# A change to a kernel

A Trainium2 kernel in Tile. Each change is traced through the code before it is run; then its result is given, and at the end why.

## The inputs

From the reference program:

~~~python
D_MODEL = 1024
BATCH = 1
SEQ = 256
DEPTH = 2
POOL_WINDOWS = (2, 4, 8, 16)
N_POOL_GROUPS = len(POOL_WINDOWS)
POOL_WIDTH = D_MODEL // 2
POOL_GROUP = POOL_WIDTH // N_POOL_GROUPS
RET_HEADS = 4
RET_QK_DIM = 64
RET_V_DIM = 128
RET_WIDTH = RET_HEADS * RET_V_DIM
RET_CHUNK = 128
ROPE_BASE = 10000.0
AB_SPLITS = (POOL_WIDTH,
             POOL_WIDTH + RET_HEADS * RET_QK_DIM,
             POOL_WIDTH + 2 * RET_HEADS * RET_QK_DIM,
             POOL_WIDTH + 2 * RET_HEADS * RET_QK_DIM + RET_WIDTH)
AB_IN = POOL_WIDTH + 2 * RET_HEADS * RET_QK_DIM + 2 * RET_WIDTH
AB_OUT_IN = POOL_WIDTH + RET_WIDTH
HGRN_HEADS = 8
HGRN_EXPAND = 128
HGRN_FDIM = HGRN_HEADS * HGRN_EXPAND
HGRN_V_DIM = D_MODEL // HGRN_HEADS
HGRN_CHUNK = 32
C_SPLITS = (HGRN_FDIM, 2 * HGRN_FDIM, 2 * HGRN_FDIM + D_MODEL)
C_IN = 2 * HGRN_FDIM + 2 * D_MODEL
PEER_HEADS = 8
PEER_NKEYS = 128
PEER_EXPERTS = PEER_NKEYS * PEER_NKEYS
PEER_KEY_DIM = 256
PEER_HALF = PEER_KEY_DIM // 2
def setup_inputs(seed=0):
    out = dict(first_inputs(seed))
    for name, value in second_inputs(seed + 1).items():
        if name != "x":
            out[name + "_2"] = value
    return out
def setup_inputs(seed=0):
    import zlib
    import numpy as np
    out = dict(_drawn_inputs(seed))
    spreads = {}
    factors = {'pool_scale': 3.537,
     'ret_norm_g': 3.624,
     'hgrn_norm_g': 4.124,
     'rw_w2_2': 64.0,
     'rw_a0_2': 10.189,
     'rw_k_k_2': 55.206,
     'rw_gn_b_2': 35.241,
     'mla_g_qa_2': 6.234,
     'mla_g_kva_2': 4.417,
     'g_ple_2': 85.418,
     'rw_a2_2': 2.828,
     'rw_k_a_2': 5.958,
     'rw_gn_w_2': 6.972,
     'g_ffn_2': 3.335}
    for name, (base, spread) in spreads.items():
        noise = np.random.default_rng([zlib.crc32(name.encode()), seed]).standard_normal(out[name].shape)
        drawn = base * np.exp(spread * noise) if base else spread * noise
        out[name] = jnp.asarray(drawn.astype(out[name].dtype))
    for name, factor in factors.items():
        out[name] = (out[name] * factor).astype(out[name].dtype)
    return out
~~~

## The kernel

This version passes the check below. Parts that the changes do not touch are left out, as marked.

~~~python
import math
import numpy as np
from contextlib import ExitStack
import concourse.bass as bass
import concourse.bacc as bacc
import concourse.tile as tile
from concourse import mybir
from concourse.bass_utils import run_bass_kernel_spmd
import concourse._compat as _compat
def _quiet(msg, *args, **kwargs):
    pass
_compat.warn_once_per_call_stack = _quiet
# ... lines 13 to 22 left out
PSUM = bass.MemoryType.PSUM
T, D = 256, 1024
# ... lines 25 to 28 left out
class Kern:
    def __init__(self, tc, ctx):
        self.tc, self.nc, self.ctx = tc, tc.nc, ctx
        nc = self.nc
        self.const = ctx.enter_context(tc.tile_pool(name="const", bufs=1))
        self.pers = ctx.enter_context(tc.tile_pool(name="pers", bufs=1))
        self.strm = ctx.enter_context(tc.tile_pool(name="strm", bufs=1))
        self.dram = ctx.enter_context(tc.tile_pool(name="hdram", bufs=1, space=bass.MemoryType.DRAM))
        self.ps = ctx.enter_context(tc.tile_pool(name="ps", bufs=1, space=PSUM))
        c = self.const
# ... lines 39 to 54 left out
        self.eps["pi/2"] = t
    stop = None
    def start(self, I):
        nc = self.nc
        self.lnc = self.const.tile([128, 4, 2, 8], F32, name="lnc")
# ... lines 60 to 65 stand in the diff
        for i in range(4):
            self.put(x, 2 * i, 2, raw[:, i * 512:i * 512 + 512])
        return x
    def bank(self, tag, dt=F32, n=512):
        return self.ps.tile([128, n], dt, name="ps_" + tag, tag=tag, bufs={"a": 4, "b": 2, "c": 2}[tag])
    def load(self, src, n=2048):
        raw = self.strm.tile([128, 2048], F32, name="raw", tag="raw", bufs=2)[:, :n]
        self.nc.sync.dma_start(raw, src)
        return raw
    def split(self, raw, lo="v"):
        n = raw.shape[-1]
        hi = self.strm.tile([128, 1024], F32R, name="whi", tag="whi", bufs=4)[:, :n]
        low = self.strm.tile([128, 1024], F32R, name="wlo", tag="wlo", bufs=4)[:, :n]
        self.nc.scalar.copy(hi, raw)
        eng = self.nc.vector if lo == "v" else self.nc.gpsimd
        eng.tensor_tensor(low, raw, hi.bitcast(F32), op=ALU.subtract)
        return hi, low
    def mm3(self, out, whi, wlo, xhi, xlo, start, stop):
        mm = self.nc.tensor.matmul
        mm(out, whi, xhi, start=start, stop=False, skip_group_check=True)
        mm(out, whi, xlo, start=False, stop=False, skip_group_check=True)
        mm(out, wlo, xhi, start=False, stop=stop, skip_group_check=True)
    def fm(self, out, w, x):
        (whi, wlo), (xhi, xlo) = w, x
        for c in range(8):
            s = slice(c * 128, c * 128 + 128)
# ... lines 92 to 96 left out
    def put(self, dst, c, n, src, scale=None, tmp=None):
        nc = self.nc
        hi, lo = (d[:, c:c + n].rearrange("p c t -> p (c t)") for d in dst)
        if scale is not None:
            nc.scalar.activation(tmp, src, AF.Copy, scale=scale)
            src = tmp
        nc.scalar.copy(hi, src)
        nc.vector.tensor_tensor(lo, src, hi.bitcast(F32), op=ALU.subtract)
    def transposed(self, src, dst, c0=0, n=8):
        for c2 in range(0, n, 2):
# ... lines 107 to 113 left out
    def transposed_tb(self, half, src, dst, tb, g, b=None):
        nc = self.nc
        ts = slice(tb * 128, tb * 128 + 128)
# ... lines 117 to 147 left out
    def row(self, pool, src, n, name, tag=None, bufs=1):
# ... lines 149 to 151 left out
    def rstd(self, v, eps, scale=1.0):
        self.nc.scalar.activation(v, v, AF.Sqrt, bias=self.eps[eps], scale=scale)
        self.nc.vector.reciprocal(v, v)
    def rows(self, half, g, name):
# ... lines 156 to 164 left out
        for tb in range(2):
# ... lines 166 to 174 left out
    def store_h(self, tb, h, owed=None):
# ... lines 176 to 180 left out
    def scaled(self, dst, src, scale, bias=None):
# ... lines 182 to 189 left out
    def layernorm(self, half, h, acc, W, layer, k, then=None):
# ... lines 191 to 194 left out
        for tb in range(2):
# ... lines 196 to 230 left out
    def mixer_ab(self, x, W):
        nc = self.nc
        sub, add, mul = ALU.subtract, ALU.add, ALU.mult
        with ExitStack() as st:
            mx = st.enter_context(self.tc.tile_pool(name="mab", bufs=1))
# ... lines 236 to 252 left out
            R = []
            for n, nm in ((0, "qr"), (1, "kr")):
# ... lines 255 to 258 left out
                nc.vector.tensor_tensor(a, p, cos.unsqueeze(1).to_broadcast([128, 2, 256]), op=mul)
                nc.vector.tensor_tensor(b, p, sin.unsqueeze(1).to_broadcast([128, 2, 256]), op=mul)
                nc.vector.tensor_tensor(r[:, 0], a[:, 0], b[:, 1], op=sub)
                nc.vector.tensor_tensor(r[:, 1], a[:, 1], b[:, 0], op=add)
                R.append(r)
            qr, kr = R
            pv = [self.bank("a") for _ in range(2)]
            self.tm(pv, W["ab_tm"][0:2], x)
            v = mx.tile([128, 2, 512], F32, name="v")
            for tb in range(2):
                nc.scalar.copy(v[:, tb], pv[tb])
            pgt = [self.bank("a") for _ in range(2)]
            self.tm(pgt, W["ab_tm"][2:4], x)
            gs = mx.tile([128, 2, 512], F32, name="gs")
            for tb in range(2):
                nc.scalar.activation(gs[:, tb], pgt[tb], AF.Silu)
                nc.gpsimd.tensor_tensor(gs[:, tb], gs[:, tb], ng, op=mul)
            P0 = mx.tile([128, 4, 256], F32, name="P0")
# ... lines 277 to 287 stand in the diff
            for tb in range(2):
                po = self.bank("a")
                for h in range(4):
                    o, vs = po[:, h * 128:h * 128 + 128], slice(h * 128, h * 128 + 128)
# ... lines 292 to 296 left out
                for h in range(4):
                    nc.vector.bn_stats(s6[:, h], po[:, h * 128:h * 128 + 128])
                    nc.vector.bn_aggr(mv[:, h], s6[:, h])
                self.rstd(mv[:, :, 1], 1e-5)
                for h in range(4):
                    nc.vector.tensor_scalar(yb[:, tb, h * 128:h * 128 + 128], po[:, h * 128:h * 128 + 128],
# ... lines 303 to 307 left out
            for i in range(2):
                nc.scalar.copy(up[:, 2 * i:2 * i + 2, 16:272], pair(2 + i).rearrange("p (a t) -> p a t", a=2))
            sm = mx.tile([128, 2, 272], F32, name="sm")
            pp = mx.tile([128, 4, 256], F32, name="pp")
            for gi in range(4):
                src, lo, w = up[:, gi], 0, 1
                for k in range(gi + 1):
                    lo += w
                    dst = sm[:, k % 2]
                    nc.vector.tensor_tensor(dst[:, lo:272], src[:, lo:272], src[:, lo - w:272 - w], op=add)
                    src, w = dst, 2 * w
                nc.vector.tensor_tensor(pp[:, gi], src[:, 16:272], inv[:, gi], op=mul)
# ... lines 320 to 329 left out
    def mixer_c(self, x, W):
        nc = self.nc
        sub, add, mul = ALU.subtract, ALU.add, ALU.mult
        with ExitStack() as st:
            mx = st.enter_context(self.tc.tile_pool(name="mc", bufs=1))
# ... lines 335 to 354 left out
            P = mx.tile([128, 4, 4, 128], F32, name="P")
# ... lines 356 to 374 left out
            lf = big("lf")
            nc.scalar.activation(flat(lf), flat(f), AF.Ln)
# ... lines 377 to 379 left out
            nc.vector.tensor_tensor_scan(flat(b), keep.rearrange("p h c s -> p (h c s)"), flat(lf), 0.0,
# ... lines 381 to 384 left out
            nc.scalar.activation(dec.rearrange("p h c -> p (h c)").unsqueeze(2), last, AF.Exp)
            eb = big("lf")
            nc.vector.tensor_tensor(ch(eb), last.to_broadcast([128, 64, 32]), ch(b), op=sub)
            nc.scalar.activation(flat(eb), flat(eb), AF.Exp)
            ko = big("ko")
            nc.vector.tensor_tensor(flat(ko), flat(eb), flat(k), op=mul)
            en = big("lf")
            nc.scalar.activation(flat(en), flat(b), AF.Exp, scale=-1.0)
            ki = big("ki")
            nc.vector.tensor_tensor(flat(ki), flat(en), flat(k), op=mul)
            nc.scalar.activation(flat(b), flat(b), AF.Exp)
            qi = big("qi")
            for i in range(4):
# ... lines 398 to 419 stand in the diff
                        for h in range(4):
                            H = hh * 4 + h
                            nc.vector.scalar_tensor_tensor(Sn[:, H], S[c][:, H], dec[:, H, c:c + 1],
                                                           p[:, h * 128:h * 128 + 128], op0=mul, op1=add)
                S.append(Sn)
            for d in range(2):
                pv = [self.bank("a") for _ in range(2)]
                self.tm(pv, W["c_tm"][4 + 2 * d:6 + 2 * d], x)
                for tb in range(2):
                    s = slice(d * 512, d * 512 + 512)
                    nc.scalar.activation(gs[:, tb, s], pv[tb], AF.Silu)
                    nc.gpsimd.tensor_tensor(gs[:, tb, s], gs[:, tb, s], ng[:, s], op=mul)
            yb = mx.tile([128, 2, D], F32, name="yb")
            sq = mx.tile([128, 128], F32, name="sq", tag="sq", bufs=2)
            for tb in range(2):
                ss = mx.tile([128, 8], F32, name="ss", tag="ss", bufs=2)
                po = []
                for hh in range(2):
                    u = tb * 2 + hh
                    p = self.bank("c")
                    for h in range(4):
                        ts = slice(tb * 128, tb * 128 + 128)
                        nc.tensor.matmul(p[:, h * 128:h * 128 + 128], ki[:, hh * 4 + h, ts], qi[:, hh * 4 + h, ts],
                                         start=True, stop=True)
                    nc.vector.copy_predicated(P[:, u], blk.bitcast(U32).unsqueeze(1).to_broadcast([128, 4, 128]),
                                              p.rearrange("p (h t) -> p h t", h=4))
                    o = self.bank("a")
                    po.append(o)
                    for h in range(4):
                        H = hh * 4 + h
                        oh, hs = o[:, h * 128:h * 128 + 128], slice(H * 128, H * 128 + 128)
                        nc.tensor.matmul(oh, P[:, u, h], v[:, tb, hs], start=h == 0, stop=False, skip_group_check=True)
                    for h in range(4):
                        H = hh * 4 + h
                        for c in range(4):
                            C = tb * 4 + c
                            if C:
                                nc.tensor.matmul(o[c * 32:c * 32 + 32, h * 128:h * 128 + 128],
                                                 qi[:, H, C * 32:C * 32 + 32], S[C][:, H],
                                                 start=False, stop=h == 3, skip_group_check=True)
                    for h in range(4):
                        H = hh * 4 + h
# ... lines 462 to 464 left out
                for H in range(8):
                    hs = slice(H * 128, H * 128 + 128)
                    nc.vector.scalar_tensor_tensor(yb[:, tb, hs], po[H // 4][:, H % 4 * 128:H % 4 * 128 + 128],
                                                   ss[:, H:H + 1], gs[:, tb, hs], op0=mul, op1=mul)
            y = self.transposed(lambda tb, c: yb[:, tb, c * 128:c * 128 + 128], self.halves())
            half = lambda name: mx.tile([128, 512], F32, name=name, tag="S", bufs=7) if name != "h" else mx.tile(
                [128, 512], F32, name=name, tag="lnh", bufs=4)
            h = self.load_h(half, W)
            acc = [[self.bank("a") for _ in range(2)] for _ in range(2)]
            for d in range(2):
                self.tm([acc[0][d], acc[1][d]], W["c_out"][2 * d:2 * d + 2], y, outer=d == 1)
            return self.layernorm(half, h, acc, W, 1, 0)
    def block2(self, x, W):
        nc = self.nc
        sub, add, mul = ALU.subtract, ALU.add, ALU.mult
# ... lines 480 to 486 stand in the diff
                t = mx.tile(shape, dt, name=name)
                nc.scalar.dma_start(t, W[name])
                return t
            pm = [self.bank("a") for _ in range(2)]
            self.tm([p[:, :416] for p in pm], W["mla_tm"], x, w=416, outer=True)
            mu = const("rw_mu", [128, 15])
            cols = const("rw_cols", [128, 2 * 4 * 2 + 5 * 4])
# ... lines 494 to 501 stand in the diff
            nc.gpsimd.memset(ones, 0.0)
            for p in range(2):
                nc.gpsimd.memset(ones[64 * p:64 * p + 64, 64 * p:64 * p + 64], 1.0)
            keep = mx.tile([128, 8, 64], F16, name="keep")
            nc.gpsimd.memset(keep, 1.0)
            nc.gpsimd.memset(keep[:, :, 0:1], 0.0)
            def shifted(i, dst, n=2):
# ... lines 509 to 513 left out
                up, w = r3(gran("up")), r3(gran("sh"))
                nc.scalar.copy(up, r3(p))
# ... lines 516 to 518 left out
                for k in range(n):
                    c = 2 * i + k
                    nc.vector.scalar_tensor_tensor(dst[k], w[:, k], mu[:, c:c + 1], up[:, k], op0=mul, op1=add)
            slot = lambda name, tag: self.strm.tile([128, 1024], F32, name=name, tag=tag, bufs=4)
            flat2 = lambda t: t.rearrange("p a t -> p (a t)")
            gr = gran("mlag")
            nc.scalar.dma_start(gr[:, :384], bass.AP(tensor=W["mla_g"].tensor, offset=W["mla_g"].offset, ap=[[0, 128], [1, 384]]))
            rope = const("k_rope", [128, 2])
            cT = slot("cT", "whi")[:, :768].rearrange("p (c t) -> p c t", c=3)
            krT = [self.bank("c"), None]
            for tb in range(2):
                cn = gran("cn")
                s = self.strm.tile([128, 2], F32, name="rs", tag="rs", bufs=4)
                parts = (slice(0, 256), slice(256, 384))
                for i, ps in enumerate(parts):
                    nc.scalar.activation(cn[:, ps], pm[tb][:, ps], AF.Square, accum_out=s[:, i:i + 1])
                    self.rstd(s[:, i:i + 1], 1e-6, 1.0 / (256, 128)[i])
                    nc.vector.scalar_tensor_tensor(cn[:, ps], pm[tb][:, ps], s[:, i:i + 1], gr[:, ps], op0=mul, op1=mul)
                kr = pm[tb][:, 384:416].rearrange("p (a i) -> p a i", a=2)
# ... lines 538 to 545 left out
            cs = gran("cs").rearrange("p (a t) -> p a t", a=2)
# ... lines 547 to 566 left out
            lwa = mx.tile([128, 2, 256], F32, name="lwa")
# ... lines 568 to 570 left out
            def cut(i, dst):
# ... lines 572 to 574 left out
                for tb in range(2):
                    nc.scalar.copy(dst[tb][:, f:f + 2], w[:, :, tb * 128:tb * 128 + 128])
# ... lines 577 to 585 left out
            for tb in range(2):
# ... lines 587 to 589 left out
                q2 = gran("q2")
                nc.scalar.activation(q2, flat(kkT[tb]), AF.Square)
                p = self.bank("c")
                mm(p, ones, q2, start=True, stop=True)
                n2 = gran("n2")
# ... lines 595 to 598 left out
            Vt = []
            for tb in range(2):
# ... lines 601 to 603 left out
                t = gran("Vt")
                nc.scalar.copy(t, p)
                Vt.append(t)
            ksum, O = [None, None], [g4("O") for _ in range(2)]
            S = [None, None]
            PR = {}
            def prep(d, tb):
# ... lines 611 to 626 stand in the diff
                nc.vector.tensor_scalar(flat(lw), flat(lw), -math.exp(-0.5), None, op0=mul)
                yield
                b = g4("b")
                fb, fl = flat(b), flat(lw)
                if d:
                    fb, fl = fb[:, ::-1], fl[:, ::-1]
# ... lines 633 to 642 stand in the diff
                AR = mx.tile([128, 4, 2, 128], F32, name="AR", tag="AR", bufs=2)
                nc.vector.scalar_tensor_tensor(AR[:, :, 0], lw, -1.0, kkT[tb], op0=mul, op1=mul)
                nc.gpsimd.tensor_tensor(AR[:, :, 1], b, rT[tb], op=mul)
                yield
                bt, kt = g4("bt"), g4("kt")
                nc.gpsimd.tensor_tensor(flat(bt), flat(kkT[tb]), flat(a), op=mul)
                nc.gpsimd.tensor_tensor(flat(bt), flat(bt), flat(e3), op=mul)
# ... lines 650 to 652 left out
                if fresh:
                    ksum[tb] = g4("ksum")
                    kd = ksum[tb]
                else:
                    kd = a
                nc.vector.scalar_tensor_tensor(flat(kd), flat(a), 1.0, flat(kT[tb]), op0=add, op1=mul)
                nc.vector.tensor_tensor(flat(kt), flat(kd), flat(e3), op=mul)
                if not fresh:
# ... lines 661 to 667 stand in the diff
                        nc.tensor.transpose(p[:, f * 128:f * 128 + 128], src[:, f] if n else AR[:, f, 0], self.ident)
                    if n == 0:
# ... lines 670 to 692 stand in the diff
                pL = self.bank("b")
                for u in range(4):
                    nc.tensor.transpose(pL[:, u * 128:u * 128 + 128], gm[:, u, 0], self.ident)
                L = gran("L")
                nc.scalar.copy(L, pL)
                bc = lambda k, dd: msk[:, dd, 2 + k].unsqueeze(1).to_broadcast([128, 4, 128])
                idb = self.ident.unsqueeze(1).to_broadcast([128, 4, 128])
                N, M = gran("N"), gran("M")
# ... lines 701 to 705 left out
                for u, (f, q) in enumerate(units):
                    mm(pY[:, u * 128:u * 128 + 128], gm[:, u, 2], Vt[tb][:, f * 128:f * 128 + 128], start=True, stop=True)
                nc.scalar.copy(AY[:, :, 0:4:3],
                               pY.rearrange("p (f a c) -> p f a c", f=2, a=4)[:, :, 0:4:3])
                yield
                for k in range(1, 6):
# ... lines 712 to 714 left out
                    us = [slice(u * 128, u * 128 + 128) for u in range(4)]
                    for u in range(4):
                        mm(pP[:, us[u]], E[:, u], N[:, us[u]], start=True, stop=True)
                    nc.scalar.copy(Ps, u4(pP))
                    yield
                    pN = self.bank("b")
                    for u in range(4):
                        mm(pN[:, us[u]], M[:, us[u]], Ps[:, u], start=True, stop=True)
                    if k < 5:
                        pM = self.bank("c")
                        for u in range(4):
                            mm(pM[:, us[u]], Ps[:, u], M[:, us[u]], start=True, stop=True)
# ... lines 727 to 731 left out
                for u, (f, q) in enumerate(units):
                    mm(pX[:, u * 128:u * 128 + 128], N[:, u * 128:u * 128 + 128],
                       AY[:, f % 2, 2 * q:2 * q + 2].rearrange("p a c -> p (a c)"), start=True, stop=True)
                X = gran("MX")
                nc.scalar.copy(X, pX)
                yield
                po = self.bank("b")
                for u, (f, q) in enumerate(units):
                    us = slice(u * 128, u * 128 + 128)
                    mm(po[:, us], X[:, us], gm[:, u, 1], start=u == 0, stop=False, skip_group_check=True)
                for u, (f, q) in enumerate(units):
                    us = slice(u * 128, u * 128 + 128)
                    mm(po[64 * q:64 * q + 64, us], Vt[tb][:, f * 128 + q * 64:f * 128 + q * 64 + 64], gm[:, u, 3],
                       start=False, stop=True, skip_group_check=True)
                pv = po.rearrange("p (f q t) -> p f q t", f=2, q=2)
                fs = slice(2 * hq, 2 * hq + 2)
                for q in range(2):
                    a, b = slice(64 * q, 64 * q + 64), slice(64 - 64 * q, 128 - 64 * q)
                    if d == tb:
                        nc.scalar.copy(O[tb][a, fs], pv[a, :, q])
                    else:
# ... lines 753 to 769 stand in the diff
                yield
            def state(d, tb):
                R = PR[d, tb]
                for c in ((1, 0) if d else (0, 1)):
                    GU = R["G"][c, 0]
                    first = S[d] is None
# ... lines 776 to 802 stand in the diff
                gens = list(gens)
                while gens:
                    for g in list(gens):
                        try:
# ... lines 807 to 811 left out
            def rwkv():
                order = [(0, 0), (1, 1), (0, 1), (1, 0)]
                yield from prep(*order[0])
                for n, (d, tb) in enumerate(order):
# ... lines 816 to 819 left out
            def finish():
                flat = lambda t: t.rearrange("p f t -> p (f t)")
                for tb in range(2):
                    p = self.bank("b")
                    mm(p, ones, flat(O[tb]), start=True, stop=True)
                    nc.vector.scalar_tensor_tensor(flat(O[tb]), p, -1.0 / 64, flat(O[tb]), op0=mul, op1=add)
                    q2 = gran("q2")
                    nc.scalar.activation(q2, flat(O[tb]), AF.Square)
                    p = self.bank("c")
                    mm(p, ones, q2, start=True, stop=True)
                    sd = gran("sd")
                    nc.scalar.activation(sd, p, AF.Sqrt, bias=self.eps[64e-5], scale=1.0 / 64)
                    nc.vector.reciprocal(sd, sd)
                    nc.vector.tensor_tensor(flat(O[tb]), flat(O[tb]), sd, op=mul)
                    bo = g4("bo")
# ... lines 835 to 851 left out
            def mla():
# ... lines 853 to 855 left out
                PB = self.strm.tile([128, 2048], F32, name="raw", tag="raw", bufs=2).rearrange("p (b a t) -> p b a t", b=2, a=2)
                vt = slot("mv", "wlo").rearrange("p (b f) -> p b f", b=2)
# ... lines 858 to 862 left out
                for g in range(2):
                    qT = slot("qT", "whi").rearrange("p (h t) -> p h t", h=4)
                    kT2 = slot("kT2", "wlo").rearrange("p (h t) -> p h t", h=4)
                    for n, dst in ((0, qT), (1, kT2)):
# ... lines 867 to 874 left out
                        for q in range(2):
                            nc.scalar.copy(dst[0:64, q:4:2], p[64 * q:64 * q + 64])
                        yield
                    p = self.bank("a").rearrange("p (a t) -> p a t", a=2)
                    for i in range(2):
                        fs = slice(512 + 256 * i + 128 * g, 640 + 256 * i + 128 * g)
                        for c in range(2):
                            mm(p[:, i], wq[:, c, fs], cT[:, c], start=c == 0, stop=c == 1)
                    r = gran("qr").rearrange("p (a t) -> p a t", a=2)
                    nc.vector.tensor_tensor(r[:, 0], p[:, 0], cosT, op=mul)
                    nc.vector.tensor_tensor(r[:, 1], p[:, 1], sinT, op=mul)
                    for j in range(4):
                        js = slice(32 * j, 32 * j + 32)
                        nc.vector.tensor_tensor(qT[64:96, j], r[js, 0], r[js, 1], op=add)
                    nc.scalar.copy(kT2[64:96], krr[:32, 0].unsqueeze(1).to_broadcast([32, 4, 256]))
                    yield
                    for j in range(4):
                        h = 4 * g + j
                        p = self.bank("a").rearrange("p (a t) -> p a t", a=2)
                        for tb in range(2):
                            mm(p[:, tb], qT[:96, j, tb * 128:tb * 128 + 128], kT2[:96, j], start=True, stop=True)
                        st4 = mx.tile([128, 2, 2], F32, name="st4", tag="st4", bufs=3)
                        nc.vector.tensor_reduce(st4[:, 0], p, axis=AX.X, op=ALU.max)
                        nc.vector.tensor_scalar(st4[:, 0], st4[:, 0], -(96 ** -0.5), None, op0=mul)
                        P, PT = PB[:, j % 2, 0].rearrange("p (a t) -> p a t", a=2), PB[:, j % 2, 1]
                        for tb in range(2):
                            nc.scalar.activation(P[:, tb], p[:, tb], AF.Exp, bias=st4[:, 0, tb:tb + 1], scale=96 ** -0.5,
# ... lines 902 to 905 left out
                        yield
                        p = self.bank("a")
                        for kb in range(2):
                            for tb in range(2):
# ... lines 910 to 922 stand in the diff
                pass
            if self.stop == "rw":
                finish()
                self.dump = yr
                return
# ... lines 928 to 930 left out
            gates = [[[None, None], [None, None]] for _ in range(2)]
            for n in range(2):
                for d in range(2):
                    p = [self.bank("a") for _ in range(2)]
                    self.tm(p, W["gates_tm"][(2 * n + d) * 2:(2 * n + d) * 2 + 2], x)
                    for tb in range(2):
                        gates[n][tb][d] = gran("gate")
# ... lines 938 to 941 left out
            for d in range(2):
                for n, y in ((1, ym), (0, yr)):
                    p = [self.bank("a") for _ in range(2)]
# ... lines 945 to 951 left out
            h = self.load_h(gran, W)
            x = self.halves()
            m = self.transposed(lambda tb, c: merged[tb][c // 4][:, c % 4 * 128:c % 4 * 128 + 128], self.halves())
            for d in range(2):
                p = [self.bank("a") for _ in range(2)]
# ... lines 957 to 963 left out
    def tail(self, half, h, acc, W, out):
        nc = self.nc
        add, mul = ALU.add, ALU.mult
        x = self.halves()
        for tb in range(2):
# ... lines 969 to 974 left out
        for d in range(2):
# ... lines 976 to 980 left out
            pg = [self.bank("a") for _ in range(2)]
# ... lines 982 to 987 left out
        for tb in range(2):
# ... lines 989 to 992 left out
    def peer(self, x, W, n, after):
        nc, tc = self.nc, self.tc
        w_q, keysT, u, v = (W[f"{k}{n}"] for k in ("wq", "keys", "u", "v"))
        sub, add, mul, eq = ALU.subtract, ALU.add, ALU.mult, ALU.is_equal
        NEG = -3.0e38
        with ExitStack() as st:
            big = st.enter_context(tc.tile_pool(name="peer", bufs=1))
# ... lines 1000 to 1092 left out
            def gslab(s, ch):
                if ch == 0:
                    Gs[s] = big.tile([128, 32, 256], F32, name="G", tag="G", bufs=2)
                G = Gs[s]
# ... lines 1097 to 1109 left out
                pg = self.bank("c")
# ... lines 1111 to 1115 left out
                nc.scalar.activation(G[:, :, t0:t0 + 16], pg.rearrange("p (t b) -> p b t", t=16), AF.Copy,
                                     scale=2.0 ** -15)
            acts = {}
            def U(j, lo):
# ... lines 1120 to 1126 left out
            def V(j, lo, todo):
                raw = self.load(v[j])
                C = acts.pop(j)
                G = Gs[j // 16]
# ... lines 1131 to 1136 left out
                for i in range(2):
                    vhi, vlo = self.split(raw[:, i * 1024:i * 1024 + 1024], lo)
                    for tb in range(2):
                        s = slice(i * 256 + tb * 128, i * 256 + tb * 128 + 128)
                        for d in range(2):
                            if acc[tb][d] is None:
                                acc[tb][d] = self.bank("a")
                            ds = slice(d * 512, d * 512 + 512)
# ... lines 1145 to 1176 left out
    def mm3t(self, out, xhi, xlo, whi, wlo, start, stop):
        mm = self.nc.tensor.matmul
        mm(out, xhi, whi, start=start, stop=False, skip_group_check=True)
        mm(out, xhi, wlo, start=False, stop=False, skip_group_check=True)
        mm(out, xlo, whi, start=False, stop=stop, skip_group_check=True)
# ... lines 1182 to 1198 left out
def k_ab():
# ... lines 1200 to 1202 left out
    t = np.arange(T)[None, :] - np.arange(128)[:, None]
    dec = [np.where(t >= 0, (1.0 - 2.0 ** (-5.0 - h)) ** np.maximum(t, 0), 0.0) * 0.125 for h in range(4)]
    cnt = [np.tile(1.0 / np.minimum(np.arange(T) + 1.0, w), (128, 1)) for w in (2, 4, 8, 16)]
    return np.concatenate([np.cos(ang), np.sin(ang)] + dec + cnt, 1).astype(f)
def k_blk(n):
    i = np.arange(128)
    return ((i[None, :] >= i[:, None]) & (i[None, :] // n == i[:, None] // n)).astype(np.float32)
def k_rw():
    i = np.arange(128)
    r, c = i[:, None], i[None, :]
    same = r // 64 == c // 64
    out = np.zeros((128, 2, 8, 128), np.float16)
    for d in range(2):
        before = (r < c) if d == 0 else (r > c)
# ... lines 1217 to 1222 left out
def lay_ab(w):
    q, k = (w[:, 512 + 256 * i:768 + 256 * i].reshape(1024, 4, 2, 32).transpose(0, 2, 1, 3).reshape(1024, 256) for i in range(2))
    return lay_fm(np.concatenate([q, k, w[:, :512]], 1)), lay_tm(w[:, 1024:2048])
def lay_u(t):
    return np.ascontiguousarray(t.reshape(128, 64, 2, 8, 128).transpose(1, 4, 2, 3, 0)).reshape(64, 128, 2048)
def lay_v(t):
    return np.ascontiguousarray(t.reshape(128, 64, 2, 1024).transpose(1, 0, 2, 3)).reshape(64, 128, 2048)
def lay_fm(w):
    n = w.shape[1] // 256
    return np.ascontiguousarray(w.reshape(8, 128, n, 2, 128).transpose(2, 1, 3, 0, 4)).reshape(n, 128, 2048)
def lay_keys(k):
    return np.ascontiguousarray(k.reshape(16, 128, 128).transpose(2, 0, 1)).reshape(128, 2048)
def layouts(I):
    L = {}
    x = I["x"][0]
# ... lines 1238 to 1243 stand in the diff
    L["ret_norm_g"] = I["ret_norm_g"][0]
    L["ab_out"] = lay_tm(I["ab_w_out"][0])
    L["ln_g"], L["ln_b"] = I["ln_g"], I["ln_b"]
    L["ln_cols"] = np.stack([np.stack([col(I[n][l, k], 8) for n in ("ln_g", "ln_b")], 1) for l in range(2) for k in range(2)], 1)
    L["rms_cols"] = np.stack([col(I[n][0], 8) for n in ("g_mix_2", "g_ffn_2", "g_ple_2")], 1)
    w = I["c_w_in"][0]
    L["c_fm"] = lay_fm(np.concatenate([w[:, 1024:2048], w[:, :1024]], 1))
    L["c_tm"] = lay_tm(w[:, 2048:])
    L["c_out"] = lay_tm(I["c_w_out"][0])
    L["hgrn_lb"] = np.ascontiguousarray(I["hgrn_lb"].reshape(2, 8, 128).transpose(2, 0, 1))
# ... lines 1254 to 1257 left out
    order = np.concatenate([np.arange(1536, 1792), np.arange(512, 1024), np.arange(512), np.arange(1024, 1536),
                            np.arange(1792, 1920)])
    L["rw_fm"] = lay_fm(rw[:, order[:1792]])
    L["rw_last"] = np.ascontiguousarray(rw[:, order[1792:]].reshape(8, 128, 128).transpose(1, 0, 2)).reshape(128, 1024)
    L["rw_mu"] = col(I["rw_mu_2"][0][order], 15)
    L["rw_cols"] = np.concatenate([col(v.reshape(-1), v.size // 128) for v in (
        I["rw_w0_2"][0], I["rw_a0_2"][0], I["rw_k_k_2"][0], I["rw_k_a_2"][0], I["rw_r_k_2"][0], I["rw_gn_w_2"][0],
        I["rw_gn_b_2"][0])], 1)
    L["rw_w2"] = I["rw_w2_2"][0].reshape(128, 512)
    L["rw_a2"] = I["rw_a2_2"][0].reshape(128, 512)
# ... lines 1268 to 1270 left out
    L["mla_tm"] = np.ascontiguousarray(w[:, :416].reshape(2, 4, 128, 416).transpose(0, 2, 1, 3)).reshape(2, 128, 1664)
    L["gates_tm"] = lay_tm(w[:, 416:])
    L["mla_g"] = np.concatenate([I["mla_g_qa_2"][0], I["mla_g_kva_2"][0]])
    q = I["mla_w_qup_2"][0].reshape(256, 8, 96)
    q = np.concatenate([q[..., :64].reshape(256, 512), q[..., 64:].reshape(256, 256),
                        np.concatenate([q[..., 80:], q[..., 64:80]], -1).reshape(256, 256)], 1)
    L["mla_wq"] = np.ascontiguousarray(q.reshape(2, 128, 1024).transpose(1, 0, 2)).reshape(128, 2048)
# ... lines 1278 to 1302 left out
~~~

## The check

Each version is built for the chip and then run in the instruction-level simulator with its race detector on. The run must end, and the outputs must be finite and agree with the reference within bounds. A version can fail by a data race, a semaphore race, a deadlock, NaN or inf, wrong values, a read of memory that it has not written, or a refusal by the build. The simulator fills memory that was never written with NaN and refuses most reads of bytes that still belong to an earlier tile. Tile gives a tile its slot at its first write; tiles of one tag take their slots in the order in which the code first writes them, while other ready work may be reordered; a deadlock over slots is found when the kernel is built.

## Change 1, to the kernel above

~~~diff
--- before.py
+++ after.py
@@ -60,6 +60,8 @@
         nc.scalar.dma_start(self.lnc, I["ln_cols"])
         self.rmc = self.const.tile([128, 3, 8], F32, name="rmc")
         nc.scalar.dma_start(self.rmc, I["rms_cols"])
+        self.rowm = self.const.tile([128, 6], F32, name="rowm")
+        nc.scalar.dma_start(self.rowm, I["k_rows"])
         self.hd, self.owed = I["x"], None
         raw = self.load(I["xT"])
         x = self.halves()
@@ -277,11 +279,12 @@
             P1 = mx.tile([128, 4, 128], F32, name="P1")
             for h in range(4):
                 p = self.bank("a")
-                hs = slice(32 * h, 32 * h + 32)
+                kz = mx.tile([128, 2, 256], F32, name="kz", tag="kz", bufs=2)
+                nc.scalar.activation(kz, kr, AF.Copy, scale=self.rowm[:, h:h + 1])
                 for a in range(2):
-                    nc.tensor.matmul(p[:, 0:256], kr[hs, a, 0:128], qr[hs, a, :], start=a == 0, stop=a == 1)
+                    nc.tensor.matmul(p[:, 0:256], kz[:, a, 0:128], qr[:, a, :], start=a == 0, stop=a == 1)
                 for a in range(2):
-                    nc.tensor.matmul(p[:, 256:384], kr[hs, a, 128:256], qr[hs, a, 128:256], start=a == 0, stop=a == 1)
+                    nc.tensor.matmul(p[:, 256:384], kz[:, a, 128:256], qr[:, a, 128:256], start=a == 0, stop=a == 1)
                 nc.vector.tensor_tensor(P0[:, h], p[:, 0:256], dec[:, h], op=mul)
                 nc.vector.tensor_tensor(P1[:, h], p[:, 256:384], dec[:, h, 0:128], op=mul)
             yb = mx.tile([128, 2, 512], F32, name="yb")
@@ -398,22 +401,28 @@
                 nc.vector.tensor_tensor(qi[:, 2 * i:2 * i + 2], pair(4 + i), b[:, 2 * i:2 * i + 2], op=mul)
             gs = mx.tile([128, 2, D], F32, name="gs")
             ng = self.row(mx, W["hgrn_norm_g"], D, "ng")
-            kot = mx.tile([128, 2, D], F32, name="kot")
-            for tb in range(2):
+            kot = {}
+            def rows_of(tb):
+                for c2 in range(2):
+                    kot[tb, c2] = mx.tile([128, 2, D], F32, name="kot", tag=("f", "lf")[c2])
                 for hh in range(2):
                     p = self.bank("c")
                     for h in range(4):
                         nc.tensor.transpose(p[:, h * 128:h * 128 + 128], ko[:, hh * 4 + h, tb * 128:tb * 128 + 128], self.ident)
-                    nc.scalar.copy(kot[:, tb, hh * 512:hh * 512 + 512], p)
+                    for c in range(4 - tb):
+                        nc.scalar.activation(kot[tb, c // 2][:, c % 2, hh * 512:hh * 512 + 512], p, AF.Copy,
+                                             scale=self.rowm[:, c:c + 1])
             S = [None]
             for c in range(7):
-                tb, r = c // 4, slice(c % 4 * 32, c % 4 * 32 + 32)
+                if c % 4 == 0:
+                    rows_of(c // 4)
+                tb, kc = c // 4, kot[c // 4, c % 4 // 2][:, c % 2]
                 Sn = mx.tile([128, 8, 128], F32, name="S", tag="S", bufs=7)
                 for hh in range(2):
                     p = self.bank("bc"[c % 2])
                     for h in range(4):
                         hs = slice((hh * 4 + h) * 128, (hh * 4 + h) * 128 + 128)
-                        nc.tensor.matmul(p[:, h * 128:h * 128 + 128], kot[r, tb, hs], v[r, tb, hs], start=True, stop=True)
+                        nc.tensor.matmul(p[:, h * 128:h * 128 + 128], kc[:, hs], v[:, tb, hs], start=True, stop=True)
                     if c == 0:
                         nc.scalar.copy(Sn[:, hh * 4:hh * 4 + 4], p.rearrange("p (h e) -> p h e", h=4))
                     else:
@@ -480,7 +489,7 @@
         mm = nc.tensor.matmul
         with ExitStack() as st:
             mx = st.enter_context(self.tc.tile_pool(name="mb", bufs=1))
-            NG = 46
+            NG = 39
             gran = lambda name, dt=F32: mx.tile([128, 512], dt, name=name, tag="g", bufs=NG)
             g4 = lambda name: gran(name).rearrange("p (f t) -> p f t", f=4)
             def const(name, shape, dt=F32):
@@ -494,8 +503,14 @@
             w0 = cols[:, 0:8].rearrange("p (d f) -> p d f", d=2)
             a0 = cols[:, 8:16].rearrange("p (d f) -> p d f", d=2)
             k_k, k_a, r_k, gn_w, gn_b = (cols[:, 16 + 4 * i:20 + 4 * i] for i in range(5))
-            w2 = const("rw_w2", [128, 512])
-            a2 = const("rw_a2", [128, 512])
+            w2, a2 = (mx.tile([128, 2, 512], F32, name=n) for n in ("w2", "a2"))
+            for t, n in ((w2, "rw_w2"), (a2, "rw_a2")):
+                nc.gpsimd.memset(t, 0.0)
+                for d in range(2):
+                    nc.scalar.dma_start(t[64 * d:64 * d + 64, d], W[n][64 * d:64 * d + 64])
+            bz, kz = (mx.tile([128, 4, 2, 128], F32, name=n) for n in ("bz", "kz"))
+            nc.gpsimd.memset(bz, 0.0)
+            nc.gpsimd.memset(kz, 0.0)
             g2 = const("rw_g2", [128, 512])
             msk = const("k_rw", [128, 2, 8, 128], F16)
             ones = mx.tile([128, 128], F32, name="ones")
@@ -611,16 +626,15 @@
                 flat = lambda t: t.rearrange("p f t -> p (f t)")
                 r = {}
                 ts = slice(tb * 128, tb * 128 + 128)
-                ds = slice(64 * d, 64 * d + 64)
                 p = self.bank("c")
                 for f in range(4):
-                    mm(p[:, f * 128:f * 128 + 128], w2[ds, f * 128:f * 128 + 128], lwa[ds, 0, ts], start=True, stop=True)
+                    mm(p[:, f * 128:f * 128 + 128], w2[:, d, f * 128:f * 128 + 128], lwa[:, 0, ts], start=True, stop=True)
                 lw = g4("lw")
                 for f in range(4):
                     nc.scalar.activation(lw[:, f], p[:, f * 128:f * 128 + 128], AF.Sigmoid, bias=w0[:, d, f:f + 1])
                 p = self.bank("c")
                 for f in range(4):
-                    mm(p[:, f * 128:f * 128 + 128], a2[ds, f * 128:f * 128 + 128], lwa[ds, 1, ts], start=True, stop=True)
+                    mm(p[:, f * 128:f * 128 + 128], a2[:, d, f * 128:f * 128 + 128], lwa[:, 1, ts], start=True, stop=True)
                 a = g4("a")
                 for f in range(4):
                     nc.scalar.activation(a[:, f], p[:, f * 128:f * 128 + 128], AF.Sigmoid, bias=a0[:, d, f:f + 1])
@@ -633,10 +647,11 @@
                 nc.vector.tensor_tensor_scan(fb, keep.rearrange("p c s -> p (c s)"), fl, 0.0, op0=mul, op1=add)
                 nc.vector.tensor_tensor(flat(lw), flat(b), flat(lw), op=sub)
                 nc.scalar.activation(flat(lw), flat(lw), AF.Exp)
-                Wd = mx.tile([128, 4, 2], F32, name="Wd", tag="Wd", bufs=3)
+                Wd = mx.tile([128, 2, 4, 2], F32, name="Wd", tag="Wd", bufs=3)
+                nc.gpsimd.memset(Wd, 0.0)
                 for q in range(2):
-                    src = b[64 * q:64 * q + 64].rearrange("p f (c s) -> p f c s", c=2)[:, :, :, 0 if d else 63]
-                    nc.scalar.activation(Wd[64 - 64 * q:128 - 64 * q], src, AF.Exp)
+                    src = b[64 * q:64 * q + 64].rearrange("p f (c s) -> p c f s", c=2)[:, :, :, 0 if d else 63]
+                    nc.scalar.activation(Wd[64 - 64 * q:128 - 64 * q, :, :, q], src, AF.Exp)
                 e3 = g4("e3")
                 nc.scalar.activation(flat(e3), flat(b), AF.Exp, scale=-1.0)
                 nc.scalar.activation(flat(b), flat(b), AF.Exp)
@@ -661,7 +676,11 @@
                     nc.gpsimd.tensor_tensor(flat(ksum[tb]), flat(ksum[tb]), flat(kd), op=add)
                 yield
                 AY = [gran("AY").rearrange("p (f a c) -> p f a c", f=2, a=4) for _ in range(2)]
-                Bt, Kt = gran("Bt"), gran("Kt")
+                Bt, Kt = [gran("Bt") for _ in range(2)], [gran("Kt") for _ in range(2)]
+                for src, dst in ((bt, bz), (kt, kz)):
+                    for q in range(2):
+                        qs = slice(64 * q, 64 * q + 64)
+                        nc.scalar.copy(dst[qs, :, q], src[qs])
                 for n, src in ((0, None), (1, bt), (2, kt)):
                     p = self.bank("c")
                     for f in range(4):
@@ -670,23 +689,23 @@
                         for hq in range(2):
                             nc.scalar.copy(AY[hq][:, :, 1:3], p[:, hq * 256:hq * 256 + 256].rearrange("p (f q c) -> p f q c", f=2, q=2))
                     else:
-                        nc.scalar.copy((Bt, Kt)[n - 1], p)
-                PR[d, tb] = dict(AR=AR, bt=bt, kt=kt, AY=AY, Bt=Bt, Kt=Kt, Wd=Wd, Q=g4("Q"), MX={}, G={}, U={})
+                        for c in range(2):
+                            nc.scalar.activation((Bt, Kt)[n - 1][c], p, AF.Copy, scale=self.rowm[:, 4 + c:5 + c])
+                PR[d, tb] = dict(AR=AR, AY=AY, Bt=Bt, Kt=Kt, Wd=Wd, Q=g4("Q"), G={})
                 yield
             def batch(d, tb, hq):
                 R = PR[d, tb]
-                AR, bt, kt, AY = R["AR"], R["bt"], R["kt"], R["AY"][hq]
+                AR, AY = R["AR"], R["AY"][hq]
                 F = (2 * hq, 2 * hq + 1)
                 units = [(f, q) for f in F for q in range(2)]
                 gm = mx.tile([128, 4, 4, 128], F32, name="gm", tag="gm", bufs=2)
                 u4 = lambda t: t.rearrange("p (u t) -> p u t", u=4)
                 m2 = msk[:, d, 0:2].unsqueeze(1).to_broadcast([128, 2, 2, 128])
                 for u, (f, q) in enumerate(units):
-                    qs = slice(64 * q, 64 * q + 64)
                     p = self.bank("a")
-                    rhs = AR[qs, f].rearrange("p a t -> p (a t)")
-                    mm(p[:, 0:256], bt[qs, f], rhs, start=True, stop=True)
-                    mm(p[:, 256:512], kt[qs, f], rhs, start=True, stop=True)
+                    rhs = AR[:, f].rearrange("p a t -> p (a t)")
+                    mm(p[:, 0:256], bz[:, f, q], rhs, start=True, stop=True)
+                    mm(p[:, 256:512], kz[:, f, q], rhs, start=True, stop=True)
                     nc.vector.tensor_tensor(gm[:, u].rearrange("p (a b) t -> p a b t", a=2),
                                             p.rearrange("p (a b t) -> p a b t", a=2, b=2), m2, op=mul)
                 yield
@@ -753,17 +772,19 @@
                         nc.vector.tensor_tensor(O[tb][a, fs], pv[a, :, q], O[tb][a, fs], op=add)
                     nc.vector.tensor_tensor(R["Q"][b, fs], pv[b, :, q], AR[a, fs, 1], op=add)
                 for c in range(2):
-                    cs = slice(64 * c, 64 * c + 64)
                     pg = self.bank("c")
-                    for u, (f, q) in enumerate(units):
-                        rows = slice(64 - 64 * q, 128 - 64 * q)
-                        hs = slice(f * 128 + q * 64, f * 128 + q * 64 + 64)
-                        o = (f % 2) * 128
-                        ma = u * 128 + (64 if q == 0 else 0)
-                        xa = u * 128 + (0 if q == 0 else 64)
-                        mm(pg[rows, o:o + 64], X[cs, ma:ma + 64], R["Bt"][cs, hs], start=True, stop=True)
-                        mm(pg[rows, o + 64:o + 128], R["Bt"][cs, hs], X[cs, xa:xa + 64], start=True, stop=False, skip_group_check=True)
-                        mm(pg[rows, o + 64:o + 128], R["Kt"][cs, hs], Vt[tb][cs, hs], start=False, stop=True, skip_group_check=True)
+                    Bc, Kc = R["Bt"][c], R["Kt"][c]
+                    for q in range(2):
+                        for f in F:
+                            u = 2 * (f % 2) + q
+                            rows = slice(64 - 64 * q, 128 - 64 * q)
+                            hs = slice(f * 128 + q * 64, f * 128 + q * 64 + 64)
+                            o = (f % 2) * 128
+                            ma = u * 128 + (64 if q == 0 else 0)
+                            xa = u * 128 + (0 if q == 0 else 64)
+                            mm(pg[rows, o:o + 64], X[:, ma:ma + 64], Bc[:, hs], start=True, stop=True)
+                            mm(pg[rows, o + 64:o + 128], Bc[:, hs], X[:, xa:xa + 64], start=True, stop=False, skip_group_check=True)
+                            mm(pg[rows, o + 64:o + 128], Kc[:, hs], Vt[tb][:, hs], start=False, stop=True, skip_group_check=True)
                     if (c, 0) not in R["G"]:
                         R["G"][c, 0] = gran("GU").rearrange("p (f a k) -> p f a k", f=4, a=2)
                     nc.scalar.copy(R["G"][c, 0][:, fs].rearrange("p f a k -> p (f a k)"), pg[:, 0:256])
@@ -776,27 +797,28 @@
                     lastc = tb == 1 - d and c == 1 - d
                     if not first:
                         po = self.bank("b")
-                        for f in range(4):
-                            for q in range(2):
-                                b, a = slice(64 - 64 * q, 128 - 64 * q), slice(64 * q, 64 * q + 64)
-                                mm(po[a, f * 64:f * 64 + 64], S[d][b, f], R["Q"][b, f, c * 64:c * 64 + 64], start=True, stop=True)
+                        for q in range(2):
+                            for f in range(4):
+                                mm(po[64 * q:64 * q + 64, f * 64:f * 64 + 64], S[d][:, f, q], R["Q"][:, f, c * 64:c * 64 + 64],
+                                   start=True, stop=True)
                         nc.vector.tensor_tensor(O[tb][:, :, c * 64:c * 64 + 64], O[tb][:, :, c * 64:c * 64 + 64],
                                                 po[:, :256].rearrange("p (f t) -> p f t", f=4), op=add)
                     if lastc:
                         continue
-                    Sn = mx.tile([128, 4, 64], F32, name="S", tag="S", bufs=3)
-                    Wb = R["Wd"][:, :, c:c + 1].to_broadcast([128, 4, 64])
-                    if first:
-                        nc.vector.tensor_tensor(Sn, GU[:, :, 1], Wb, op=mul)
-                    else:
-                        nc.vector.tensor_tensor(Sn, S[d], GU[:, :, 1], op=add)
+                    Sn = mx.tile([128, 4, 2, 64], F32, name="S", tag="S", bufs=3)
+                    Wb = R["Wd"][:, c].unsqueeze(3).to_broadcast([128, 4, 2, 64])
+                    s1 = GU[:, :, 1]
+                    if not first:
                         ps = self.bank("c")
-                        for f in range(4):
-                            for q in range(2):
-                                b = slice(64 - 64 * q, 128 - 64 * q)
-                                mm(ps[b, f * 64:f * 64 + 64], GU[b, f, 0], S[d][b, f], start=True, stop=True)
-                        nc.vector.tensor_tensor(Sn, Sn, ps[:, :256].rearrange("p (f k) -> p f k", f=4), op=add)
-                        nc.vector.tensor_tensor(Sn, Sn, Wb, op=mul)
+                        for q in range(2):
+                            for f in range(4):
+                                mm(ps[64 - 64 * q:128 - 64 * q, f * 64:f * 64 + 64], GU[:, f, 0], S[d][:, f, q], start=True, stop=True)
+                        s1 = mx.tile([128, 4, 64], F32, name="s1", tag="s1", bufs=2)
+                        for q in range(2):
+                            b = slice(64 - 64 * q, 128 - 64 * q)
+                            nc.gpsimd.tensor_tensor(s1[b], S[d][b, :, q], GU[b, :, 1], op=add)
+                        nc.vector.tensor_tensor(s1, s1, ps[:, :256].rearrange("p (f k) -> p f k", f=4), op=add)
+                    nc.vector.tensor_tensor(Sn, s1.unsqueeze(2).to_broadcast([128, 4, 2, 64]), Wb, op=mul)
                     S[d] = Sn
                     yield
             def interleave(*gens):
@@ -910,13 +932,12 @@
                                 o = kb * 256 + tb * 128
                                 nc.tensor.transpose(p[:, o:o + 128], P[:, tb, kb * 128:kb * 128 + 128], self.ident)
                         nc.scalar.copy(PT, p)
-                        if j % 2 == 0:
+                        if j % 2:
                             po = self.bank("a")
-                        q = slice(64 * (j % 2), 64 * (j % 2) + 64)
-                        for kb in range(2):
-                            mm(po[q, :256], vt[:, kb, h * 64:h * 64 + 64], PT[:, kb * 256:kb * 256 + 256],
-                               start=kb == 0, stop=kb == 1)
-                        if j % 2:
+                            for kb in range(2):
+                                for q in range(2):
+                                    mm(po[64 * q:64 * q + 64, :256], vt[:, kb, (h - 1 + q) * 64:(h + q) * 64],
+                                       PB[:, q, 1, kb * 256:kb * 256 + 256], start=kb == 0, stop=kb == 1)
                             self.put(ym, h // 2, 1, po[:, :256])
                         yield
             for _ in interleave(rwkv(), mla()):
@@ -1238,6 +1259,8 @@
     L["x"] = x
     L["xT"] = np.ascontiguousarray(x.reshape(T, 8, 128).transpose(2, 1, 0)).reshape(128, 2048)
     L["k_ab"] = k_ab()
+    i = np.arange(128)[:, None]
+    L["k_rows"] = np.concatenate([i // 32 == np.arange(4), i // 64 == np.arange(2)], 1).astype(np.float32)
     L["ab_fm"], L["ab_tm"] = lay_ab(I["ab_w_in"][0])
     L["pool_w"] = np.ascontiguousarray(I["pool_w"][0].transpose(1, 0, 2))
     L["pool_scale"] = col(I["pool_scale"][0], 4)
~~~

### Trace

1. The diff, hunk by hunk.
- `start`: new tile `rowm` [128, 6], loaded from `k_rows`.
- `mixer_ab`: `kz` (tag "kz", bufs 2) is `kr` scaled by `rowm[:, h]`; the matmuls contract over 128 partitions.
- `mixer_c`: `kot` becomes four tiles [128, 2, D] on tags "f" and "lf", masked per chunk; the matmuls use all rows.
- `block2`: `NG` goes from 46 to 39.
- `w2`, `a2` become [128, 2, 512], memset then half-loaded; new `bz`, `kz` [128, 4, 2, 128].
- `prep`: matmuls on `w2[:, d]`, `a2[:, d]`; `Wd` becomes [128, 2, 4, 2] with a memset; `Bt`, `Kt` become two granules each; copies into `bz`, `kz`.
- `batch`: matmuls on `bz`, `kz`; the `pg` loop is reordered with masked `Bc`, `Kc`.
- `state`: `Sn` becomes [128, 4, 2, 64]; new `s1`; full-row matmuls into `po`, `ps`.
- `mla`: the `po` matmuls for two heads are issued together at odd `j`, `kb` outer, `q` inner.
- `layouts`: `k_rows`.

2. `rowm`. Columns 0 to 3 are `i // 32 == h`, columns 4 and 5 are `i // 64 == c`, which gives [128, 6]. The DMA in `start` is the only writer and precedes every read. The lines that declare `I["k_rows"]` in DRAM are left out.

3. `mixer_ab`. Does masking one operand reproduce `kr[hs]` against `qr[hs]`? For h = 0 `kz` keeps partitions 0 to 31, for h = 3 partitions 96 to 127. The other rows are 0 times a written `kr`, against `r[:, 0]` and `r[:, 1]` written on all 128 partitions, so they add zero. The group on `p[:, 0:256]` gets both matmuls before the second `start=True` clears the bank's bits. `kz` for h = 2 takes the slot of h = 0 after that head's four matmuls, which need nothing later.

4. `mixer_c`, values. `rows_of(0)` writes `kot[0, 0][:, 0:2]` and `kot[0, 1][:, 0:2]` for both `hh`. `rows_of(1)` runs c = 0 to 2, so `kot[1, 1][:, 1]` stays unwritten. The reader at c = 4, 5, 6 takes `kot[1, 0][:, 0]`, `kot[1, 0][:, 1]`, `kot[1, 1][:, 0]`. `range(7)` ends before the unwritten half. The mask column equals `c % 4`, matching the old slice `r`.

5. `mixer_c`, slots. Each `kot` is 2 × 1024 × 4 = 8192 bytes. `big` is left out, so its size and `bufs` cannot be read. On tag "lf" the order is `lf`, `eb`, `en`, `kot[0, 1]`, `kot[1, 1]`; the printed read of `en` is the `ki` product, before `rows_of`. With a single slot, `kot[1, 0]` waits for the matmuls of c = 0, 1 and `kot[1, 1]` for those of c = 2, 3. Those matmuls depend on `rows_of(0)` and on banks "b" and "c", which for c = 2 and 3 are drained by the earlier `Sn` writes. Nothing points forward to `rows_of(1)`, so the printed lines form no cycle.

6. `w2`, `a2`. GpSimd memsets SBUF, then a scalar-queue DMA writes `t[64d:64d+64, d]`. Tile records the write-after-write on the tile and emits the wait. `w2[:, d]` is zero outside half d, and the two values of d already read both halves of `lwa`. The product is unchanged.

7. `bz`, `kz`. One tile each, rewritten by every `prep`. Could `prep` of the next pair overwrite them before `batch` reads them? The read is in the first segment of `batch`, before its first `yield`; the write is in the last segment of `prep`. The body of the `rwkv` loop that orders them is left out. Only the blocks `dst[qs, :, q]` are ever copied; the others keep the memset zero. `AR[:, f]` is written on all partitions.

8. `Wd`. `src` is [64, c, f] after the index, and the destination `Wd[.., :, :, q]` is [64, 2, 4], which agrees. Half `64 - 64q` holds the decay at index q and zero at index 1 − q. The memset covers the whole tile on each allocation, so the broadcast read meets no unwritten bytes.

9. The `pg` loop. For c = 0, q = 0, f = F[0]: rows 64 to 127, `start=True` on columns 0:64, `start=True` on 64:128, then one accumulate on 64:128. The group closes before f = F[1] opens columns 128:256. `u = 2 * (f % 2) + q` matches the order of `units`. `Bc` masks the time rows in the first two products and `Kc` in the third, replacing `cs`.

10. `state`. `Sn[:, f, q] = s1 * Wb` is nonzero only on half `64 - 64q`. The `po` matmul therefore contracts `S[d][:, f, q]` with `R["Q"]` over half b only, and `R["Q"][b, fs]` is written for both q. For `ps` with q = 0, the output is partitions 64 to 127, `GU[:, f, 0]` is [128, 64] and the moving operand is zero on partitions 0 to 63. `s1[b]` takes `S[d][b, :, q]`, the live block, with all GpSimd operands in SBUF on the same partitions. The vector add has one PSUM input. With bufs 3, `Sn` needs one slot beside `S[0]` and `S[1]`.

11. `mla`. At j = 1, g = 0, h = 1 the issue order into one bank is: (kb 0, q 0) partitions 0 to 63 `start=True`; (kb 0, q 1) partitions 64 to 127 `start=True`; (kb 1, q 0) accumulate; (kb 1, q 1) accumulate. Does the second start clear the first group's bits? The Trainium skill, "PSUM — Partial Sum Buffer", states that the cleared region is the bank times the quadrants the matmul writes, and that groups in different quadrants of one bank are independent. The second start touches quadrants 2 and 3 only, so the third matmul adds. These lines carry no `skip_group_check=True`; what the group check does with this interleaving is not printed, and the Trainium skill does not say. `PB[:, 0, 1]` was written by `nc.scalar.copy(PT, p)` at j = 0 and `PB[:, 1, 1]` at j = 1. At j = 2 the rewrite of `PB[:, 0, 1]` follows those reads by Tile's tracking. The columns of `vt` are heads 0 and 1, and at h = 7 they end at 512.

12. Space in pool "mb", per partition. Freed: 7 × 2048 = 14336 bytes. Added: `w2`, `a2` 4096; `bz`, `kz` 8192; `S` 3 × 1024 = 3072; `s1` 2048; `Wd` 96. That is 17504, a net growth of 3168 bytes. The total cannot be formed from the printed lines.

13. Granules. Does tag "g" with 39 slots suffice? Each live `PR` entry holds two more granules (`Bt`, `Kt` twice), while `bt` and `kt` now die inside `prep` instead of living into `batch`. The peak count depends on lines left out, and no printed line shows more than 39 live.

14. Weighing. No printed line gives a certain fault. The open possibilities, in the order they would be met, are at build: space from step 12, slots from step 13; then in the simulator the group check from step 11 and wrong values from step 7. Each rests on unseen lines. The riskiest new access is the interleaved accumulate into `po` in `mla`, closed by `po[64 * q:64 * q + 64, :256]`, which keeps the two groups in separate quadrants. The version should pass.

Verdict before the run: it passes the check (chance of passing: 62 in 100).

### Result

The version passed the check.

## Why change 1 passed

A near version deadlocked:

~~~text
DeadlockException: Deadlock detected!
Tile kot_11688 (needed by I-11695, InstActivation from kernel.py::413) is waiting for a slot of tag 'f' of pool 'mc' (bufs=1); all of that tag's slots are held by kot_11668.
Tile ps_c_11720 (needed by I-11721, InstMatmult from kernel.py::423) is waiting for a slot of tag 'c' of pool 'ps' (bufs=2); all of that tag's slots are held by ps_c_11690, ps_c_11698.
Tile whi_12265 (needed by I-12267, InstTensorCopy from kernel.py::81) is waiting for a slot of tag 'whi' (without tag= or offset=, a tile's tag is its name) of pool 'strm' (bufs=4); all of that tag's slots are held by whi_12197, whi_12201, whi_12207, whi_12211.
[cut]
~~~

From that version to this one:

~~~diff
--- before.py
+++ after.py
@@ -403,5 +403,5 @@
             ng = self.row(mx, W["hgrn_norm_g"], D, "ng")
             kot = {}
-            for tb in range(2):
+            def rows_of(tb):
                 for c2 in range(2):
                     kot[tb, c2] = mx.tile([128, 2, D], F32, name="kot", tag=("f", "lf")[c2])
@@ -415,4 +415,6 @@
             S = [None]
             for c in range(7):
+                if c % 4 == 0:
+                    rows_of(c // 4)
                 tb, kc = c // 4, kot[c // 4, c % 4 // 2][:, c % 2]
                 Sn = mx.tile([128, 8, 128], F32, name="S", tag="S", bufs=7)
~~~

The tightest place is the reuse of tags "f" and "lf" for four `kot` tiles. The message gives tag 'f' `bufs=1`, so `kot[1, 0]` gets its slot only after the readers of `kot[0, 0]`, the matmuls of c = 0 and 1, are done.

The near version wrote both `tb` before the `c` loop. Its two PSUM tiles for the tb = 1 transposes (four transposes each) then took both slots of tag "c" (`"c": 2`), and could be freed only after the activations into `kot[1, 0]`. The matmul of c = 0 needs `self.bank("bc"[c % 2])`, tag "b", but c = 1 needs tag "c", and tiles of one tag are first written in code order. That closes the cycle: `kot_11688` waits for 'f' held by `kot_11668`, and `ps_c_11720` waits for 'c' held by `ps_c_11690` and `ps_c_11698`. In the near version line 413 is the activation into `kot` and line 423 the product with `kc`. Counting tiles and instructions in code order from `kot_11668` makes `kot_11688` the tile `kot[1, 0]`, `ps_c_11690` and `ps_c_11698` the two tb = 1 transpose tiles, and `ps_c_11720` the first tile of the c = 1 product. The `whi` line is likely a follower. Tile found this while building, so no program resulted.

`if c % 4 == 0: rows_of(c // 4)` breaks the cycle: the tb = 1 transposes ask for "c" after the products of c = 0 to 3, which free both `kot` slots. The rule is Tile's slot order, with the counts from the code and the message. The chip was not run.

The trace in hindsight. Step 5 decided it: it assumed one slot, which the message confirms for 'f', and showed that the matmuls of c = 0 to 3 need nothing from `rows_of(1)`. Step 12 recounts: 14336 freed, 4096 + 8192 + 3072 + 2048 + 96 = 17504 added, 3168 net in "mb". Steps 5, 7, 12 and 13 rested on left-out lines, step 11 on unprinted behaviour of the group check. The pass settles, for the build and the simulator, the space, the 39 granules, the group check on the interleaved `po` matmuls and the order of `bz`, `kz` rewrites against `batch`. Step 14 ranked `po` riskiest; the run points to the `kot` slots.

To carry over. When new tiles share a single-slot tag, list the readers that free the slot and check that every PSUM tag those readers need is not already held, earlier in code order, by the producer of the waiting tile.
